# A change to a kernel

A Trainium2 kernel in raw Bass. Each change is traced through the code before it is run; then its result is given, and at the end why.

## The inputs

From the reference program:

~~~python
D_MODEL = 1024
BATCH = 1
SEQ = 256
DEPTH = 2
HEAD_DIM = 64
NORM_EPS = 1e-6
NEG = -1e30
N_EVEN = (DEPTH + 1) // 2
N_ODD = DEPTH // 2
A_HEADS = 8
A_PATTERNS = ((128, 1), (512, 4), (2048, 16))
A_WIDTH = A_HEADS * HEAD_DIM
B_HEADS = 8
B_Q_LORA = D_MODEL // 4
B_KV_LORA = D_MODEL // 8
B_NOPE = HEAD_DIM
B_ROPE = HEAD_DIM // 2
B_V = HEAD_DIM
B_QBLOCK = 128
ROPE_THETA = 10000.0
B_WIDTH = B_HEADS * B_V
IN_E_WIDTH = 3 * A_WIDTH + B_Q_LORA + B_KV_LORA + B_ROPE
MIX_E_WIDTH = A_WIDTH + B_WIDTH
C_HEADS = D_MODEL // HEAD_DIM
C_WIDTH = C_HEADS * HEAD_DIM
GRID_W = 64
NA_ROWS = 8
NA_COLS = 16
NA_KEY_COLS = 2 * NA_COLS
D_FF = ((8 * D_MODEL // 3 + 255) // 256) * 256
N_EXPERTS = 8
TOP_K = 2
D_FF_EXPERT = 7 * D_MODEL // 2
kernel_name = "hybrid_dilated_mla_natten_moe_encoder"
_drawn_inputs = setup_inputs
def setup_inputs(seed: int = 0) -> dict:
    key = jax.random.key(seed)
    keys = iter(jax.random.split(key, 32))
    f32 = jnp.float32
    def normal(shape, fan_in):
        return jax.random.normal(next(keys), shape, f32) * (fan_in ** -0.5)
    def gain(shape):
        return 1.0 + 0.05 * jax.random.normal(next(keys), shape, f32)
    return {
        "x": jax.random.normal(next(keys), (BATCH, SEQ, D_MODEL), f32),
        "ln_mix_e": gain((N_EVEN, D_MODEL)),
        "w_in_e": normal((N_EVEN, D_MODEL, IN_E_WIDTH), D_MODEL),
        "mla_q_norm": gain((N_EVEN, B_Q_LORA)),
        "mla_w_uq": normal((N_EVEN, B_Q_LORA, B_HEADS * (B_NOPE + B_ROPE)), B_Q_LORA),
        "mla_kv_norm": gain((N_EVEN, B_KV_LORA)),
        "mla_w_ukv": normal((N_EVEN, B_KV_LORA, B_HEADS * (B_NOPE + B_V)), B_KV_LORA),
        "w_out_e": normal((N_EVEN, MIX_E_WIDTH, D_MODEL), MIX_E_WIDTH),
        "ln_ffn_e": gain((N_EVEN, D_MODEL)),
        "ffn_w_gate": normal((N_EVEN, D_MODEL, D_FF), D_MODEL),
        "ffn_w_up": normal((N_EVEN, D_MODEL, D_FF), D_MODEL),
        "ffn_w_down": normal((N_EVEN, D_FF, D_MODEL), D_FF),
        "ln_mix_o": gain((N_ODD, D_MODEL)),
        "na_w_qkv": normal((N_ODD, D_MODEL, 3 * C_WIDTH), D_MODEL),
        "na_rpb": 0.1 * jax.random.normal(next(keys), (N_ODD, C_HEADS, 2 * NA_ROWS - 1, 2 * NA_COLS - 1), f32),
        "na_w_out": normal((N_ODD, C_WIDTH, D_MODEL), C_WIDTH),
        "ln_ffn_o": gain((N_ODD, D_MODEL)),
        "moe_router": normal((N_ODD, D_MODEL, N_EXPERTS), D_MODEL),
        "moe_w_gate": normal((N_ODD, N_EXPERTS, D_MODEL, D_FF_EXPERT), D_MODEL),
        "moe_w_up": normal((N_ODD, N_EXPERTS, D_MODEL, D_FF_EXPERT), D_MODEL),
        "moe_w_down": normal((N_ODD, N_EXPERTS, D_FF_EXPERT, D_MODEL), D_FF_EXPERT),
        "ln_final": gain((D_MODEL,)),
    }
def setup_inputs(seed=0):
    import zlib
    import numpy as np
    out = dict(_drawn_inputs(seed))
    spreads = {}
    factors = {'mla_q_norm': 4.611,
     'mla_kv_norm': 3.174,
     'ln_mix_o': 4.27,
     'na_rpb': 3.966,
     'ln_ffn_o': 3.456}
    for name, (base, spread) in spreads.items():
        noise = np.random.default_rng([zlib.crc32(name.encode()), seed]).standard_normal(out[name].shape)
        drawn = base * np.exp(spread * noise) if base else spread * noise
        out[name] = __import__('jax').numpy.asarray(drawn.astype(out[name].dtype))
    for name, factor in factors.items():
        out[name] = (out[name] * factor).astype(out[name].dtype)
    return out
~~~

## The kernel

This version passes the check below. Parts that the changes do not touch are left out, as marked.

~~~python
from contextlib import ExitStack
import numpy as np
import concourse.bass as bass
from concourse import mybir
ALU = mybir.AluOpType
ACT = mybir.ActivationFunctionType
F32 = mybir.dt.float32
F32R = mybir.dt.float32r
BF16 = mybir.dt.bfloat16
I32 = mybir.dt.int32
U32 = mybir.dt.uint32
AX_X = mybir.AxisListType.X
P = 128
D = 1024
SEQ = 256
T = SEQ // P
KD = D // P
HALF = 512
# ... lines 19 to 21 left out
AH, BH, CH = 8, 8, 16
A_W = AH * HD
# ... lines 24 to 26 left out
E, EFF = 8, 3584
GRID_W, NA_COLS = 64, 16
RPB_R, RPB_C = 15, 31
# ... lines 30 to 34 left out
MOE_STEPS = EFF // HALF
MOE_UNITS = 6 * MOE_STEPS
GAP = 20
U_IN = 0
U_OUT0 = U_IN + 8
U_FFN = U_OUT0 + 4
U_QKV = U_FFN + 3 * FFN_STEPS
U_OUT1 = U_QKV + 12
U_MOE = U_OUT1 + 4
IN_COLS = [(3 * A_W, QL), (3 * A_W + QL, KVL + ROPE)] + [(256 * i, 256) for i in range(6)]
X_TILES = {1: 0, 2: 4, 3: 8, 4: 12}
XN_ROWS = {"na": 2, 4: 4}
BY_HALF = (U_OUT0, U_OUT1)
# ... lines 48 to 53 stand in the diff
C_ID, C_TRI, C_IOTA, C_ONES = 1152, 1280, 1408, 1664
C_TOK, C_FREE = 1792, 1800
C_ALL = 1802
def constants():
    c = np.zeros((P, C_ALL), np.float32)
# ... lines 59 to 71 left out
    first = np.clip(col - NA_COLS // 2, 0, GRID_W - NA_COLS)
    key = np.arange(GRID_W)
    inside = (key[None] >= first[:, None]) & (key[None] < first[:, None] + NA_COLS)
# ... lines 75 to 84 left out
class Unit:
    def __init__(self, s, k=0):
        self.s, self.k = s, k
    def count(self, ahead=0):
        return self.k * RING + (self.s + 1 + ahead)
    def early(self, back):
        return isinstance(self.k, int) and self.s < back
    @property
    def raw(self):
        return self.s % RING
    @property
    def part(self):
        return self.s % PARTS
    def filled(self):
        return self.k * 16 + 16 * (self.s // RING + 1)
def trunk(nc, x, ln_mix_e, w_in_e, mla_q_norm, mla_w_uq, mla_kv_norm, mla_w_ukv, w_out_e,
          ln_ffn_e, ffn_w_gate, ffn_w_up, ffn_w_down, ln_mix_o, na_w_qkv, na_rpb, na_w_out,
          ln_ffn_o, moe_router, moe_w_gate, moe_w_up, moe_w_down, ln_final, gain_cols, tables, out):
    with ExitStack() as ctx:
# ... lines 104 to 111 left out
        xn = sb("xn", [P, T, D])
        t_hi = sb("t_hi", [P, KD, SEQ], F32R)
        t_lo = sb("t_lo", [P, KD, SEQ], F32R)
        h_hi = sb("h_hi", [P, 2, HALF], F32R)
# ... lines 116 to 121 left out
        router = sb("router", [P, KD, E])
# ... lines 123 to 132 left out
        banks = ctx.enter_context(nc.psum_tensor("banks", [P, 8, HALF], F32))
        ident = tab[:, C_ID:C_ID + P]
# ... lines 135 to 179 left out
        logits_t = hid[0:E, 0:SEQ]
        x_t = part_of(1024, 2048).rearrange("p (k s) -> p k s", k=KD)
# ... lines 182 to 187 left out
        logits = r[:, 0:16].rearrange("p (t e) -> p t e", t=T)
# ... lines 189 to 215 left out
        rstd = small[:, 6:8]
# ... lines 217 to 225 left out
        hi_done, lo_done, used = sem("hi_done"), sem("lo_done"), sem("used")
# ... lines 227 to 234 left out
        lt_mm, lt_out = sem("lt_mm"), sem("lt_out")
# ... lines 236 to 239 left out
        std_done, rstd_done, xn_ready = sem("std_done"), sem("rstd_done"), sem("xn_ready")
        t_mm, t_hi_done, t_lo_done = sem("t_mm"), sem("t_hi_done"), sem("t_lo_done")
# ... lines 242 to 246 left out
        s_mm, s_read, s_biased = sem("s_mm"), sem("s_read"), sem("s_biased")
# ... lines 248 to 264 left out
        route_step = sem("route_step")
# ... lines 266 to 283 left out
        def moe_sweep(eng, first, middle, edge, last, sweep, ahead=None):
# ... lines 285 to 299 left out
        def _(sp):
# ... lines 301 to 340 left out
            def first(base, sweep):
# ... lines 342 to 361 left out
            for t in range(T):
                sp.wait_ge(xn_ready, XN_ROWS[4] + t + 1)
                sp.dma_start(out[0, t * P:(t + 1) * P, :], xn[:, t, :]).then_inc(out_sent, 16)
            sp.wait_ge(out_sent, 16 * T)
        @block.scalar
        def _(act):
            act.dma_start(tab[:, C_ID:C_ID + P], tables[:, C_ID:C_ID + P]).then_inc(ident_in, 16)
            act.dma_start(gain_t[:], gain_cols.rearrange("p (n k) -> p n k", n=4)).then_inc(gain_in[0], 16)
            def hi(u, n=UNIT):
                act.wait_ge(raw_full[u.raw], u.filled())
                if not u.early(PARTS):
                    act.wait_ge(used, u.count(-PARTS))
                act.copy(w_hi[:, u.part, 0:n], raw[:, u.raw, 0:n]).then_inc(hi_done, 1)
            def warm(func):
                act.activation(warm_out.pop(), one, func)
            def norm_stats(n, after=None):
                warm(ACT.Sqrt)
                for t in range(T):
# ... lines 380 to 383 left out
                    act.activation(xn[:, t, :], xres[:, t, :], ACT.Square,
# ... lines 385 to 389 left out
            def turned_hi(q, n, bank):
                for i in range(4):
                    act.wait_ge(t_mm, 4 * q + i + 1)
                    for k in (2 * i, 2 * i + 1):
                        last = act.activation(t_hi[:, k, :], banks[:, bank + i, (k % 2) * SEQ:(k % 2 + 1) * SEQ],
                                              ACT.Copy, scale=gain_t[:, n, k:k + 1])
                    last.then_inc(t_hi_done, 1)
            def row_stats(n):
                for t in range(T):
                    act.activation(xn[:, t, :], xres[:, t, :], ACT.Square,
# ... lines 400 to 405 stand in the diff
                    act.copy(t_hi[:, 2 * i:2 * i + 2, :],
                             banks[:, i, :].rearrange("p (k s) -> p k s", k=2)).then_inc(t_hi_done, 1)
            act.wait_ge(tab_b, 1)
            warm(ACT.Sqrt)
            for t in range(T):
                act.wait_ge(x_in[t], 16)
                act.activation(xn[:, t, :], xres[:, t, :], ACT.Square,
                               accum_out=sums_sq[:, t:t + 1]).then_inc(ss_done, 1)
            act.wait_ge(gain_in[0], 16)
            for i in range(4):
                act.wait_ge(t_mm, i + 1)
                for k in (2 * i, 2 * i + 1):
                    last = act.activation(t_hi[:, k, :], banks[:, i, (k % 2) * SEQ:(k % 2 + 1) * SEQ], ACT.Copy,
                                          scale=gain_t[:, 0, k:k + 1])
                last.then_inc(t_hi_done, 1)
# ... lines 421 to 423 left out
                act.copy(w_hi[:, 0, cut], raw[:, 0, cut]).then_inc(w0_hi if i < 3 else hi_done, 1)
            act.wait_ge(ms_done, 2)
            act.activation(std[:], mean_sq[:], ACT.Sqrt).then_inc(std_done, 2)
            act.dma_start(router[:], moe_router[0].rearrange("(k p) n -> p k n", p=P)).then_inc(router_in, 16)
            in_dst = [ql[:], kl[:], None, None] + [ka_t[0][:, 2 * i:2 * i + 2, :] for i in range(2)] \
                + [va[:, :, 0:256], va[:, :, 256:512]]
            def queries(dst, i, src):
                for half in range(2):
                    rows_h = slice(HD * half, HD * half + HD)
                    last = act.copy(dst[rows_h, 2 * i:2 * i + 2, half, :], src[rows_h])
                return last
            def in_out(i):
                act.wait_ge(used, U_IN + i + 1)
# ... lines 437 to 439 left out
                elif i in (4, 5):
                    act.wait_ge(k_scaled, i - 3)
                    last = act.copy(in_dst[i], k_tmp_a[:, i - 4])
# ... lines 443 to 466 left out
            act.copy(r_row[:], banks[:, 3, 0:SEQ]).then_inc(row_out, 1)
            act.wait_ge(tables_in, 32)
            act.copy(mask_b[:], tab[:, C_MASK:C_MASK + GRID_W]).then_inc(tab_b, 1)
# ... lines 470 to 473 left out
            act.copy(kvn_t[:], banks[:, 1, 0:SEQ]).then_inc(lat_a, 1)
# ... lines 475 to 492 left out
            for h in range(BH):
                act.wait_ge(lat_p, 4 + h)
                act.copy(lat_t[0][h][0:BK, :], banks[0:BK, h % 4, :]).then_inc(lat_a, 1)
# ... lines 496 to 505 left out
            def prob_out(n):
# ... lines 507 to 511 left out
                act.copy(turned_c[n % 4] if n >= 16 else turned[n % 2], banks[:, T_BANK[n % 2], :]).then_inc(pt_out, 1)
# ... lines 513 to 529 left out
            act.copy(r_row[:], banks[:, 3, 0:SEQ]).then_inc(row_out, 1)
# ... lines 531 to 535 left out
            def ffn_act(j, jj):
# ... lines 537 to 539 left out
                act.copy(h_hi[:, jj, :], hid[:]).then_inc(h_hi_done, 1)
# ... lines 541 to 553 left out
            def qkv_out(i):
                act.wait_ge(used, U_QKV + i + 1)
# ... lines 556 to 560 left out
                elif i < 8:
                    act.wait_ge(k_scaled, 2 + i - 3)
                    last = act.copy(kc_t[0][i - 4], k_tmp_c[:, i - 4])
                else:
                    act.wait_ge(rstd_done, 6)
                    for t in range(T):
                        last = act.activation(vc[:, t, 256 * (i - 8):256 * (i - 8) + 256], src[:, t, :], ACT.Copy,
                                              scale=rstd[:, t:t + 1])
                last.then_inc(proj_out, 1)
            for i in range(9):
                hi(Unit(U_QKV + 3 + i))
                if i == 1:
                    act.wait_ge(row_mm, 3)
                    act.copy(r_row[:], banks[:, 3, 0:SEQ]).then_inc(row_out, 1)
# ... lines 575 to 580 left out
            hi(Unit(U_OUT1))
            qkv_out(10)
            hi(Unit(U_OUT1 + 1))
            prob_out(16)
            softmax(20, "neighbourhood", 4)
            prob_out(17)
            softmax(21, "neighbourhood", 5)
            qkv_out(11)
            hi(Unit(U_OUT1 + 2))
            for n in range(22, 16 + CH + 4):
# ... lines 591 to 604 stand in the diff
                act.activation(part_of(5120 + D * t, D), xres[:, t, :], ACT.Square, accum_out=sums_sq[:, t:t + 1]).then_inc(ss_done, 1)
            act.wait_ge(ms_done, 8)
            act.activation(std[:], mean_sq[:], ACT.Sqrt).then_inc(std_done, 2)
            warm(ACT.Exp)
            act.wait_ge(route_v, 2)
# ... lines 610 to 612 left out
            def gather_hi(v, sweep):
                for i in range(2):
                    act.wait_ge(gath_mm, (v - sweep) * 2 + (i - 1))
                    act.copy(t_hi[:, 4 * i:4 * i + 4, 0:P],
                             banks[:, 2 + i, :].rearrange("p (k s) -> p k s", k=4)).then_inc(gath_hi, 1)
            def first_hi(v):
                for i, b in enumerate(PAIR_BANK):
                    act.wait_ge(pair_mm, v // E * 4 + i + 1)
                    for k in range(2):
                        kk = 2 * i + k
                        last = act.activation(t_hi[:, kk, 0:P], banks[:, b, k * P:(k + 1) * P], ACT.Copy,
                                              scale=gain_t[:, 3, kk:kk + 1])
                    last.then_inc(pair_hi, 1)
            def silu(u, bank=4):
                act.wait_ge(used, u.count())
                act.activation(act_g[:], banks[:, bank, :], ACT.Silu, scale=rs_s[:]).then_inc(silu_done, 1)
            def hid_t_hi(s, slot=0):
                act.wait_ge(ht_mm, s + 1)
                act.copy(h_hi[:, slot, :], banks[:, 6, :]).then_inc(h_hi_done, 1)
            def comb_copy(v):
                act.wait_ge(comb_mm, v + 1)
                act.copy(comb[:], banks[:, 7, 0:SEQ]).then_inc(comb_out, 1)
            def y_scaled(u, v, sweep):
                act.wait_ge(used, u.count())
                act.wait_ge(slot_set, v - sweep + 1)
                act.wait_ge(add_done, v - sweep + 1)
                for c in range(2):
                    act.activation(y_tok[:, c * HALF:(c + 1) * HALF], banks[:, c, :], ACT.Copy,
                                   scale=gate_s[:]).then_inc(y_free, 1)
            def y_copy(u):
                act.wait_ge(used, u.count())
                for c in range(2):
                    act.copy(y_hi[:, c * HALF:(c + 1) * HALF], banks[:, c, :]).then_inc(y_out, 1)
# ... lines 646 to 653 left out
            def first(base, sweep):
# ... lines 655 to 715 left out
            for t in range(T):
                act.wait_ge(x_tile, X_TILES[4] + t + 1)
                act.activation(xn[:, t, :], xres[:, t, :], ACT.Square, accum_out=sums_sq[:, t:t + 1]).then_inc(ss_done, 1)
# ... lines 719 to 721 left out
        def _(dve):
# ... lines 723 to 726 left out
            def lo(u, n=UNIT):
                dve.wait_ge(hi_done, u.count())
                dve.tensor_tensor(w_lo[:, u.part, 0:n], raw[:, u.raw, 0:n],
                                  w_hi[:, u.part, 0:n].bitcast(F32), ALU.subtract).then_inc(lo_done, 1)
            def norm_apply(n, gain):
                for t in range(T):
# ... lines 733 to 737 left out
                    dve.reciprocal(rstd[:, col], std[:, col]).then_inc(rstd_done, 1)
                    dve.wait_ge(rstd_done, 2 * n + t + 1)
                    dve.wait_ge(gain_in[n], 16)
                    dve.scalar_tensor_tensor(out=xn[:, t, :], in0=xres[:, t, :], scalar=rstd[:, col],
                                             in1=gain_rows[gain], op0=ALU.mult, op1=ALU.mult).then_inc(xn_ready, 1)
            def turned_lo(q, n, bank):
                for i in range(4):
                    dve.wait_ge(t_hi_done, 4 * q + i + 1)
                    for k in (2 * i, 2 * i + 1):
                        last = dve.scalar_tensor_tensor(
                            out=t_lo[:, k, :], in0=banks[:, bank + i, (k % 2) * SEQ:(k % 2 + 1) * SEQ],
                            scalar=gain_t[:, n, k:k + 1], in1=t_hi[:, k, :].bitcast(F32),
                            op0=ALU.mult, op1=ALU.subtract)
                    last.then_inc(t_lo_done, 1)
            def row_factors(n):
                dve.wait_ge(ss_done, 2 * n + 2)
                dve.tensor_scalar(mean_sq[:], sums_sq[:], 1.0 / D, EPS, ALU.mult, ALU.add).then_inc(ms_done, 2)
                dve.wait_ge(std_done, 2 * n + 2)
                dve.reciprocal(rstd[:], std[:]).then_inc(rstd_done, 2)
                dve.wait_ge(rstd_done, 2 * n + 2)
                dve.tensor_scalar(rq[:], rstd[:], HD ** -0.5, None, ALU.mult)
# ... lines 759 to 764 stand in the diff
                    dve.tensor_tensor(t_lo[:, 2 * i:2 * i + 2, :],
                                      banks[:, i, :].rearrange("p (k s) -> p k s", k=2),
                                      t_hi[:, 2 * i:2 * i + 2, :].bitcast(F32), ALU.subtract).then_inc(t_lo_done, 1)
            dve.wait_ge(gain_in[0], 16)
            for i in range(4):
                dve.wait_ge(t_hi_done, i + 1)
                for k in (2 * i, 2 * i + 1):
                    last = dve.scalar_tensor_tensor(out=t_lo[:, k, :], in0=banks[:, i, (k % 2) * SEQ:(k % 2 + 1) * SEQ],
                                                    scalar=gain_t[:, 0, k:k + 1], in1=t_hi[:, k, :].bitcast(F32),
                                                    op0=ALU.mult, op1=ALU.subtract)
                last.then_inc(t_lo_done, 1)
                dve.wait_ge(w0_hi if i < 3 else hi_done, i + 1 if i < 3 else 1)
                cut = slice(i * UNIT // 4, (i + 1) * UNIT // 4)
                dve.tensor_tensor(w_lo[:, 0, cut], raw[:, 0, cut], w_hi[:, 0, cut].bitcast(F32),
                                  ALU.subtract).then_inc(w0_lo if i < 3 else lo_done, 1)
            dve.wait_ge(ss_done, 2)
            dve.tensor_scalar(mean_sq[:], sums_sq[:], 1.0 / D, EPS, ALU.mult, ALU.add).then_inc(ms_done, 2)
            dve.tensor_copy(ident_b[:], ident).then_inc(tab_b, 1)
            dve.wait_ge(std_done, 2)
            dve.reciprocal(rstd[:], std[:]).then_inc(rstd_done, 2)
            dve.wait_ge(rstd_done, 2)
            dve.tensor_scalar(rq[:], rstd[:], HD ** -0.5, None, ALU.mult)
            for t in range(T):
                last = dve.tensor_scalar(diag[:, t, :], ident, rstd[:, t:t + 1], None, ALU.mult)
# ... lines 789 to 791 left out
            def rest(dst, dst_hi, bank, n_out):
                dve.wait_ge(proj_out, n_out)
                dve.tensor_tensor(dst, banks[:, bank, :].rearrange("p (a b) -> p a b", a=2), dst_hi.bitcast(F32),
                                  ALU.subtract).then_inc(qk_rest, 1)
            def rest_queries(q, i, bank, n_out):
                dve.wait_ge(proj_out, n_out)
                src = banks[:, bank, :].rearrange("p (a b) -> p a b", a=2)
                for half in range(2):
                    rows_h = slice(HD * half, HD * half + HD)
                    hi_h, lo_h = (w[rows_h, 2 * i:2 * i + 2, half, :] for w in q)
                    last = dve.tensor_tensor(lo_h, src[rows_h], hi_h.bitcast(F32), ALU.subtract)
                last.then_inc(qk_rest, 1)
            def in_rest(i):
                if i < 4:
                    rest_queries(qa_t, i - 2, 4 + i % 4, i + 1)
                else:
                    c = slice(2 * (i - 4), 2 * (i - 4) + 2)
                    dve.wait_ge(proj_out, i + 1)
                    dve.tensor_tensor(ka_t[1][:, c, :], k_tmp_a[:, i - 4], ka_t[0][:, c, :].bitcast(F32),
                                      ALU.subtract).then_inc(qk_rest, 1)
            def k_scale(i):
                dve.wait_ge(used, U_IN + i + 1)
# ... lines 814 to 870 left out
            for h in range(BH):
                dve.wait_ge(lat_a, 6 + h)
                dve.tensor_tensor(lat_t[1][h][0:BK, :], banks[0:BK, h % 4, :], lat_t[0][h][0:BK, :].bitcast(F32),
                                  ALU.subtract).then_inc(lat_v, 1)
            def row_max(n, kind, h):
# ... lines 876 to 887 left out
                if kind == "dilated":
# ... lines 889 to 893 left out
                    last.then_inc(s_read, 1)
                else:
                    for t in range(T):
                        cut = slice(t * SEQ, (t + 1) * SEQ)
                        first = (2 - 2 * t) * RPB_C + GRID_W - 1
# ... lines 899 to 905 left out
                    last.then_inc(s_read, 1)
                dve.wait_ge(s_read, n + 1 if n < 16 else n + 1 - BH)
                dve.tensor_reduce(neg_max[:, b, :], prob[:, b, :].rearrange("p (t s) -> p t s", t=T), AX_X, ALU.max,
                                  negate=True).then_inc(max_ready, 1)
            def head_group(g, col):
# ... lines 911 to 914 left out
                for t in range(T):
                    dve.tensor_tensor(
                        xn[:, t, col:col + 512].rearrange("p (h c) -> p h c", h=8),
                        banks[:, 4 + t, :].rearrange("p (h c) -> p h c", h=8),
                        row_sum[:, t, c0:c0 + 8].unsqueeze(2).broadcast_to([P, 8, HD]),
                        ALU.mult).then_inc(xn_ready if g % 2 else heads_out, 1)
            for n in range(AH + BH):
                row_max(n, "dilated" if n < AH else "latent", n % 8)
                if n in (5, 9, 13):
                    lo(Unit(U_OUT0 + n // 4 - 1))
# ... lines 925 to 927 left out
            split_t_lo(1)
            def residual(bank, u):
                dve.wait_ge(used, u + 1)
                for t in range(T):
                    both = xres[:, t, :].rearrange("p (a b) -> p a b", a=2)
                    dve.tensor_tensor(both, both, banks[:, bank + 2 * t:bank + 2 * t + 2, :],
                                      ALU.add).then_inc(x_tile, 1)
            def residual_by_half(n, bank, u, factor=None):
                for c in range(2):
                    if c == 0:
                        dve.wait_ge(half_mm, n)
                    else:
# ... lines 940 to 946 stand in the diff
                            dve.scalar_tensor_tensor(out=cols, in0=out_half, scalar=factor[:, t:t + 1], in1=cols,
# ... lines 948 to 954 stand in the diff
            def ffn_dve(u_g, u_u, j, jj):
                dve.wait_ge(used, u_g.count())
                both = lambda w: w.rearrange("p (k s) -> p k s", k=2)
                dve.tensor_tensor(both(act_g), both(banks[:, 4 + 2 * jj, :]),
                                  r_row[:].unsqueeze(1).broadcast_to([P, 2, SEQ]), ALU.mult).then_inc(gate_scaled, 1)
                dve.wait_ge(silu_done, j + 1)
                dve.wait_ge(used, u_u.count())
                dve.tensor_tensor(hid[:], act_g[:], banks[:, 5 + 2 * jj, :], ALU.mult).then_inc(hid_done, 1)
                dve.wait_ge(h_hi_done, j + 1)
                dve.tensor_tensor(h_lo[:, jj, :], hid[:], h_hi[:, jj, :].bitcast(F32),
                                  ALU.subtract).then_inc(h_lo_done, 1)
            dve.wait_ge(row_out, 2)
            ffn_dve(Unit(U_FFN), Unit(U_FFN + 1), 0, 0)
            with dve.Fori(0, (FFN_STEPS - 1) // 2) as it:
                for jj in range(2):
                    for i in range(3):
                        lo(Unit(U_FFN + 3 + 3 * jj + i, it))
                    ffn_dve(Unit(U_FFN + 2 + 3 * jj, it), Unit(U_FFN + 3 + 3 * jj, it), it * 2 + (jj + 1),
# ... lines 973 to 979 stand in the diff
            def rest_keys(u):
                dve.wait_ge(proj_out, 12 + u + 1)
                dve.tensor_tensor(kc_t[1][u], k_tmp_c[:, u], kc_t[0][u].bitcast(F32), ALU.subtract).then_inc(qk_rest, 1)
            for i in range(8):
                lo(Unit(U_QKV + 3 + i))
                if i < 4:
                    rest_queries(qc_t, i, 4 + i % 4, 8 + i + 1)
                else:
                    dve.wait_ge(used, U_QKV + i + 1)
# ... lines 989 to 997 left out
            dve.tensor_copy(rank_b[:, 1, :], ones).then_inc(rank_in, 1)
            for n in range(16, 16 + CH):
                if n == 29:
                    head_group(2, 0)
# ... lines 1002 to 1012 stand in the diff
                                  ALU.subtract).then_inc(xn_lo_done, 1)
            dve.wait_ge(x_tile, X_TILES[4])
            for t in range(T):
                dve.tensor_copy(xn_split[0][:, t, :], xres[:, t, :]).then_inc(xn_hi_done, 1)
            x_lo(0)
            x_lo(1)
# ... lines 1019 to 1027 stand in the diff
            last.then_inc(route_step, 1)
            dve.wait_ge(route_step, 2)
            dve.wait_ge(std_done, 8)
            dve.reciprocal(rstd[:], std[:]).then_inc(rstd_done, 2)
            for t in range(T):
                dve.max_index(out=top_i[:, t, :], in_max=top_v[:, t, :], in_values=logits[:, t, :])
            dve.tensor_tensor(top_w[:, :, 0], top_v[:, :, 1], top_v[:, :, 0], ALU.subtract).then_inc(route_step, 1)
            dve.wait_ge(route_step, 3)
            dve.tensor_copy(top_f[:], top_i[:]).then_inc(route_step, 1)
            dve.wait_ge(route_step, 4)
            experts = tab[:, C_IOTA:C_IOTA + E].unsqueeze(1).unsqueeze(1).broadcast_to([P, T, 2, E])
            chosen = top_f[:, :, 0:2].unsqueeze(3).broadcast_to([P, T, 2, E])
            dve.tensor_tensor(one_ab[:], chosen, experts, ALU.is_equal).then_inc(route_step, 1)
            dve.wait_ge(route_step, 5)
# ... lines 1042 to 1044 left out
            dve.tensor_tensor(top_w[:, :, 0], top_w[:, :, 0], rstd[:], ALU.mult).then_inc(route_v, 1)
            dve.tensor_copy(token_in[:, :, 3:4], rstd[:].unsqueeze(2)).then_inc(rs_in, 1)
            dve.wait_ge(route_mm, 2)
            dve.wait_ge(route_m, 1)
            dve.scalar_tensor_tensor(out=place[:], in0=banks[:, 6, 0:16].rearrange("p (t e) -> p t e", t=T),
                                     scalar=1.0, in1=mask[:], op0=ALU.add, op1=ALU.mult).then_inc(route_step, 1)
            dve.wait_ge(route_step, 6)
# ... lines 1052 to 1057 left out
            dve.tensor_reduce(most, banks[:, 6, 16:24], AX_X, ALU.max).then_inc(route_step, 1)
            dve.wait_ge(route_a, 1)
            dve.tensor_scalar(top_w[:, :, 2], top_w[:, :, 1], 1.0, None, ALU.add).then_inc(route_step, 1)
            dve.wait_ge(route_step, 7)
            dve.tensor_copy(over[:], most).then_inc(over_set, 1)
            dve.wait_ge(route_step, 8)
            dve.reciprocal(top_w[:, :, 2], top_w[:, :, 2]).then_inc(route_step, 1)
            dve.wait_ge(route_step, 9)
            dve.tensor_tensor(top_w[:, :, 3], top_w[:, :, 1], top_w[:, :, 2], ALU.mult).then_inc(route_step, 1)
            dve.wait_ge(route_step, 10)
            for t in range(T):
                last = dve.tensor_scalar(gate[:, t, :], one_ab[:, t, 0, :], top_w[:, t, 2:3], None, ALU.mult)
            last.then_inc(route_step, 1)
            dve.wait_ge(route_step, 11)
# ... lines 1072 to 1075 left out
            def gather_lo(v, sweep):
                for i in range(2):
                    dve.wait_ge(gath_hi, (v - sweep) * 2 + (i - 1))
                    dve.tensor_tensor(t_lo[:, 4 * i:4 * i + 4, 0:P],
                                      banks[:, 2 + i, :].rearrange("p (k s) -> p k s", k=4),
                                      t_hi[:, 4 * i:4 * i + 4, 0:P].bitcast(F32), ALU.subtract).then_inc(gath_lo, 1)
# ... lines 1082 to 1100 left out
            def hid_t_lo(s, slot=0):
                dve.wait_ge(h_hi_done, s + (FFN_STEPS + 1))
                dve.tensor_tensor(h_lo[:, slot, :], banks[:, 6, :], h_hi[:, slot, :].bitcast(F32),
                                  ALU.subtract).then_inc(h_lo_done, 1)
# ... lines 1105 to 1119 left out
            def y_split(v):
                for c in range(2):
                    cols = slice(c * HALF, (c + 1) * HALF)
                    dve.wait_ge(y_out, v * 2 + (c + 1))
                    dve.tensor_tensor(y_lo[:, cols], banks[:, c, :], y_hi[:, cols].bitcast(F32),
                                      ALU.subtract).then_inc(y_rest, 1)
# ... lines 1126 to 1146 left out
            def first(base, sweep):
# ... lines 1148 to 1215 left out
        def _(pe):
            def three(out, a_hi, a_lo, b_hi, b_lo, start, stop):
                pe.matmul(out, a_hi, b_hi, start=start, stop=False)
                pe.matmul(out, a_lo, b_hi, start=False, stop=False)
                return pe.matmul(out, a_hi, b_lo, start=False, stop=stop)
# ... lines 1221 to 1223 left out
            def transpose_xn(q, before):
                for t in range(T):
                    pe.wait_ge(xn_ready, before + t + 1)
                    for i in range(4):
                        for k in range(2):
                            c = (2 * i + k) * P
                            last = pe.transpose(banks[:, i, (2 * k + t) * P:(2 * k + t + 1) * P],
                                                xn[:, t, c:c + P], ident)
                        if t == T - 1:
                            last.then_inc(t_mm, 1)
            def columns(u, bank, n, transposed, split=None):
                pe.wait_ge(lo_done, u.count())
                hi_w, lo_w = unit_parts(u, KD, n)
                for m in range(2):
                    cut = slice(m * P, (m + 1) * P)
                    dst = banks[:, bank, m * 256:m * 256 + (256 if transposed else n)]
                    for k in range(KD):
                        if split is not None and m == 0 and k % 2 == 0:
                            pe.wait_ge(t_lo_done, 4 * split + k // 2 + 1)
                        if transposed:
                            last = three(dst, hi_w[:, k, cut], lo_w[:, k, cut], t_hi[:, k, :], t_lo[:, k, :],
                                         k == 0, k == KD - 1)
                        else:
                            last = three(dst, t_hi[:, k, cut], t_lo[:, k, cut], hi_w[:, k, :], lo_w[:, k, :],
                                         k == 0, k == KD - 1)
                return last
            def rows(u, bank, lhs_hi, lhs_lo, n_t, start, stop):
                pe.wait_ge(lo_done, u.count())
                hi_w, lo_w = unit_parts(u, 2, D)
                for i in range(2):
# ... lines 1254 to 1260 stand in the diff
                pe.wait_ge(lo_done, u.count())
                hi_w, lo_w = unit_parts(u, 2, D)
                for c in range(2):
# ... lines 1264 to 1270 stand in the diff
                last.then_inc(used, 1)
            def turn_x(n, bank):
                for c in range(2):
                    for t in range(T):
                        pe.wait_ge(x_tile, 4 * (n - 1) + 2 * c + t + 1)
                        for k in range(4):
                            kk = 4 * c + k
                            last = pe.transpose(banks[:, bank + kk // 2, (2 * (kk % 2) + t) * P:(2 * (kk % 2) + t + 1) * P],
                                                xres[:, t, kk * P:(kk + 1) * P], ident)
                            if t == T - 1 and k % 2 == 1:
                                last.then_inc(t_mm, 1)
            def keep_busy(bank, n):
                for _ in range(n):
                    pe.matmul(banks[:, bank, :].rearrange("p (r c) -> p r c", r=4), ident_b[:],
# ... lines 1285 to 1290 left out
            for t in range(T):
                pe.wait_ge(x_in[t], 16)
                for i in range(4):
                    for k in range(2):
                        c = (2 * i + k) * P
                        last = pe.transpose(banks[:, i, (2 * k + t) * P:(2 * k + t + 1) * P], xres[:, t, c:c + P], ident)
                    if t == T - 1:
                        last.then_inc(t_mm, 1)
            def first_columns():
                hi_w, lo_w = unit_parts(Unit(0), KD, QL)
                for k in range(KD):
                    if k % 2 == 0:
                        pe.wait_ge(w0_lo if k < 6 else lo_done, k // 2 + 1 if k < 6 else 1)
                        pe.wait_ge(t_lo_done, k // 2 + 1)
                    for m in range(2):
                        cut = slice(m * P, (m + 1) * P)
                        last = three(banks[:, 4 + 3 * m, 0:QL], t_hi[:, k, cut], t_lo[:, k, cut],
                                     hi_w[:, k, :], lo_w[:, k, :], k == 0, k == KD - 1)
                last.then_inc(used, 1)
# ... lines 1310 to 1315 left out
            def in_proj(i):
# ... lines 1317 to 1322 left out
                columns(Unit(i), 4 + i % 4, IN_COLS[i][1], 2 <= i < 6).then_inc(used, 1)
# ... lines 1324 to 1361 left out
            def scores(n, kind, h):
                b = S_BANK[n % 4]
                if n >= 4:
                    if n - 4 < AH:
                        pe.wait_ge(s_read, n - 3)
                    elif n - 4 < AH + BH:
                        pe.wait_ge(exp_done, n - 3)
                    else:
                        pe.wait_ge(s_read, n - 3 - BH)
# ... lines 1371 to 1384 left out
                for t in range(T):
# ... lines 1386 to 1389 left out
                    last = three(dst, *(w[:, h // 2, h % 2, t * P:(t + 1) * P] for w in q),
                                 *k, kind == "dilated", True)
                last.then_inc(s_mm, 1)
            def turn_probs(n):
# ... lines 1394 to 1397 left out
                for k in range(2):
                    for t in range(T):
                        last = pe.transpose(banks[:, T_BANK[n % 2], (2 * k + t) * P:(2 * k + t + 1) * P],
                                            prob[:, b, t * SEQ + k * P:t * SEQ + (k + 1) * P], ident)
# ... lines 1402 to 1417 left out
            for n in range(AH + BH + 4):
                if n < AH + BH:
                    scores(n, "dilated" if n < AH else "latent", n % 8)
                if 2 <= n < AH + BH + 2:
                    turn_probs(n - 2)
                if n >= 4:
# ... lines 1424 to 1437 stand in the diff
                columns(u_g, 4 + 2 * jj, 256, True, split).then_inc(used, 1)
                if split is not None:
                    spread_rows(2)
                columns(u_u, 5 + 2 * jj, 256, True).then_inc(used, 1)
# ... lines 1442 to 1448 stand in the diff
                                 zero_b[:].unsqueeze(1).broadcast_to([P, 4, P]), start=True, stop=False)
            ffn_gate_up(Unit(U_FFN), Unit(U_FFN + 1), 0, 0, 2)
            pe.wait_ge(tab_b, 3)
            pe.wait_ge(row_out, 2)
            for b in range(4):
                clear(b)
            with pe.Fori(0, (FFN_STEPS - 1) // 2) as it:
                for jj in range(2):
                    ffn_gate_up(Unit(U_FFN + 2 + 3 * jj, it), Unit(U_FFN + 3 + 3 * jj, it), it * 2 + (jj + 1),
                                (jj + 1) % 2)
# ... lines 1459 to 1465 stand in the diff
                if i >= 4:
                    pe.wait_ge(proj_out, 8 + i - 3)
                    pe.wait_ge(qk_rest, 4 + i - 3)
                columns(Unit(U_QKV + i), 4 + i % 4, 256, True, 3 if i == 0 else None).then_inc(used, 1)
                if i == 1:
                    spread_rows(3)
            def value_unit(u):
# ... lines 1473 to 1476 left out
                columns(Unit(U_QKV + 8 + u), 4 + u % 2, 256, False).then_inc(used, 1)
# ... lines 1478 to 1498 left out
            turn_probs(19)
            for n in range(7, CH + 6):
                if n < CH:
                    na_scores(n)
# ... lines 1503 to 1521 stand in the diff
            pe.wait_ge(rank_in, 1)
            tri_b, ones_b = rank_b[:, 0, :], rank_b[:, 1, :]
            pe.matmul(banks[:, 6, 0:E], tri_b, mask_m[:, 0, :], start=True, stop=True)
            pe.matmul(banks[:, 6, E:2 * E], tri_b, mask_m[:, 1, :], start=True, stop=False)
# ... lines 1526 to 1529 left out
            def gather(v, sweep):
                pe.wait_ge(pick_ready, sweep + 1)
                for k in range(KD):
# ... lines 1533 to 1546 left out
            def turn_rows(g):
                pe.wait_ge(x_tok_in, g * 16 + 16)
                for k in range(KD):
                    last = pe.transpose(banks[:, 2 + k // 4, (k % 4) * P:(k % 4 + 1) * P],
                                        x_tok[:, k * P:(k + 1) * P], ident)
                    if k % 4 == 3:
                        last.then_inc(gath_mm, 1)
            def gate_up(base, units, gathered=None, bank=4, between=None, slot=None):
                for i in range(4):
                    if slot is not None and i == 2:
                        slots(slot)
                    if between is not None and i == 2:
                        turn_hid(between)
                    u = unit_of(base, *units[i])
                    pe.wait_ge(lo_done, u.count())
                    hi_w, lo_w = unit_parts(u, 4, HALF)
                    for k in range(4):
# ... lines 1564 to 1566 left out
                        last = three(banks[:, bank + i // 2, :], t_hi[:, kk, 0:P], t_lo[:, kk, 0:P],
                                     hi_w[:, k, :], lo_w[:, k, :], kk == 0, kk == KD - 1)
                    last.then_inc(used, 1)
            def moe_down(base, units, s, start=False, stop=False, which=(0, 1), slot=0):
                pe.wait_ge(h_hi_done, s + (FFN_STEPS + 1))
# ... lines 1572 to 1578 stand in the diff
                pe.wait_ge(hid_done, s + (FFN_STEPS + 1))
                for k in range(4):
                    last = pe.transpose(banks[:, 6, k * P:(k + 1) * P], hid[:, k * P:(k + 1) * P], ident)
                last.then_inc(ht_mm, 1)
            def turn_pick(v):
                pe.wait_ge(pickc_ready, v + 1)
                pe.wait_ge(y_add, v * 4 + 1)
                for t in range(T):
                    last = pe.transpose(banks[:, 7, t * P:(t + 1) * P], pick_c[:, t, :], ident)
                last.then_inc(comb_mm, 1)
            def scatter(v, s):
# ... lines 1590 to 1592 left out
                for i, (t, c) in enumerate(((0, 0), (1, 0), (0, 1), (1, 1))):
                    if t == 0:
                        pe.wait_ge(y_rest, v * 2 + (c + 1))
                    cols = slice(c * HALF, (c + 1) * HALF)
                    dst, lhs = banks[:, SCAT_BANK[i], :], comb[:, t * P:(t + 1) * P]
                    pe.matmul(dst, lhs, y_hi[:, cols], start=True, stop=False)
                    pe.matmul(dst, lhs, y_lo[:, cols], start=False, stop=True).then_inc(scat_mm, 1)
# ... lines 1600 to 1606 left out
            def first(base, sweep):
# ... lines 1608 to 1612 left out
                gate_up(base, [(0, i, 0) for i in range(4)], sweep * E, slot=sweep * E)
                gate_up(base, [(0, 4 + i, 0) for i in range(4)], bank=2, between=s)
# ... lines 1615 to 1631 left out
            def last(e, base, sweep):
                v = e + sweep * E
                s = v * MOE_STEPS + (MOE_STEPS - 1)
                units = [(e, 38 + i, 0) for i in range(2)]
# ... lines 1636 to 1651 left out
        def _(pool):
# ... lines 1653 to 1673 left out
            for h in range(AH):
# ... lines 1675 to 1678 left out
                if h >= len(bias_a):
                    pool.wait_ge(s_read, h - len(bias_a) + 1)
# ... lines 1681 to 1684 left out
            pool.wait_ge(bias_ready, AH)
            pool.wait_ge(used, U_IN + 8)
# ... lines 1687 to 1690 left out
            pool.wait_ge(s_mm, AH + BH)
            zeros(slice(AH // 2, CH // 2))
            pool.wait_ge(q_zero, 2)
            pool.wait_ge(s_read, AH + CH)
# ... lines 1695 to 1722 left out
            def experts(sweep):
# ... lines 1724 to 1738 left out
                if not sweep:
                    pool.wait_ge(gain_in[3], 16)
                    for t in range(T):
                        pool.tensor_tensor(xn[:, t, :], xres[:, t, :], gain_rows[1], ALU.mult).then_inc(xg_ready, 1)
                    for t in range(T):
                        pool.wait_ge(xg_ready, t + 1)
                        pool.dma_start(rows_d[t * P:(t + 1) * P, :], xn[:, t, :]).then_inc(rows_out, 16)
# ... lines 1746 to 1785 left out
~~~

## The check

Each version is built for the chip and then run in the instruction-level simulator with its race detector on. The run must end, and the outputs must be finite and agree with the reference within bounds. A version can fail by a data race, a semaphore race, a deadlock, NaN or inf, wrong values, a read of memory that it has not written, or a refusal by the build. The simulator fills memory that was never written with NaN and refuses most reads of bytes that still belong to an earlier tile.

## Change 1, to the kernel above

~~~diff
--- before.py
+++ after.py
@@ -48,6 +48,7 @@
 S_BANK, T_BANK = (0, 1, 2, 7), (3, 6)
 SCAT_BANK = (6, 7, 2, 3)
 PAIR_BANK = (2, 3, 0, 1)
+OUT_BANK = {U_OUT0: (4, 5, 6, 7), U_OUT1: (0, 1, 2, 7)}
 C_DIST, C_LNC = 0, 512
 C_COS, C_SIN = 1024, 1056
 C_MASK = 1088
@@ -400,6 +401,12 @@
                                    accum_out=sums_sq[:, t:t + 1]).then_inc(ss_done, 1)
                 act.wait_ge(ms_done, 2 * n + 2)
                 act.activation(std[:], mean_sq[:], ACT.Sqrt).then_inc(std_done, 2)
+            def split_group_hi(q, g, bank):
+                for i in range(2):
+                    c = 4 * g + 2 * i
+                    act.wait_ge(t_mm, 4 * q + 2 * g + i + 1)
+                    act.copy(t_hi[:, c:c + 2, :],
+                             banks[:, bank[i], :].rearrange("p (k s) -> p k s", k=2)).then_inc(t_hi_done, 1)
             def split_t_hi(q):
                 for i in range(4):
                     act.wait_ge(t_mm, 4 * q + i + 1)
@@ -591,14 +598,16 @@
                 prob_out(n - 4)
                 if n < 16 + CH:
                     softmax(n, "neighbourhood", n - 16)
-            split_t_hi(4)
+                if n == 16 + CH + 2:
+                    split_group_hi(4, 0, (0, 1))
+            split_group_hi(4, 1, (3, 6))
             for i in range(3):
                 hi(Unit(U_OUT1 + 3 + i))
             warm(ACT.Sqrt)
             for i in range(4):
                 act.wait_ge(t_mm, 20 + i + 1)
                 for k in (2 * i, 2 * i + 1):
-                    last = act.activation(x_t[:, k, :], banks[:, i, (k % 2) * SEQ:(k % 2 + 1) * SEQ], ACT.Copy,
+                    last = act.activation(x_t[:, k, :], banks[:, 3 + i, (k % 2) * SEQ:(k % 2 + 1) * SEQ], ACT.Copy,
                                           scale=gain_t[:, 3, k:k + 1])
                 last.then_inc(t_hi_done, 1)
             for t in range(T):
@@ -759,6 +768,12 @@
                 for t in range(T):
                     last = dve.tensor_scalar(diag[:, t, :], ident, rstd[:, t:t + 1], None, ALU.mult)
                 last.then_inc(diag_ready, 1)
+            def split_group_lo(q, g, bank):
+                for i in range(2):
+                    c = 4 * g + 2 * i
+                    dve.wait_ge(t_hi_done, 4 * q + 2 * g + i + 1)
+                    dve.tensor_tensor(t_lo[:, c:c + 2, :], banks[:, bank[i], :].rearrange("p (k s) -> p k s", k=2),
+                                      t_hi[:, c:c + 2, :].bitcast(F32), ALU.subtract).then_inc(t_lo_done, 1)
             def split_t_lo(q):
                 for i in range(4):
                     dve.wait_ge(t_hi_done, 4 * q + i + 1)
@@ -940,7 +955,7 @@
                         dve.wait_ge(used, u + 1)
                     for t in range(T):
                         cols = xres[:, t, c * HALF:(c + 1) * HALF]
-                        out_half = banks[:, bank + 2 * t + c, :]
+                        out_half = banks[:, bank[2 * t + c], :]
                         if factor is None:
                             dve.tensor_tensor(cols, cols, out_half, ALU.add).then_inc(x_tile, 1)
                         else:
@@ -948,7 +963,7 @@
                                                      op0=ALU.mult, op1=ALU.add).then_inc(x_tile, 1)
             for i in range(3):
                 lo(Unit(U_OUT0 + 3 + i))
-            residual_by_half(1, 4, U_OUT0 + 3)
+            residual_by_half(1, OUT_BANK[U_OUT0], U_OUT0 + 3)
             turned_lo(2, 1, 0)
             row_factors(1)
             lo(Unit(U_FFN + 2))
@@ -973,7 +988,7 @@
                             (jj + 1) % 2)
             lo(Unit(U_QKV))
             lo(Unit(U_QKV + 1))
-            residual_by_half(2, 0, U_FFN + 32, rstd)
+            residual_by_half(2, range(4), U_FFN + 32, rstd)
             turned_lo(3, 2, 4)
             row_factors(2)
             lo(Unit(U_QKV + 2))
@@ -1002,11 +1017,12 @@
                 row_max(n, "neighbourhood", n - 16)
                 if n in (19, 21, 22):
                     lo(Unit(U_OUT1 + (19, 21, 22).index(n)))
+            split_group_lo(4, 0, (0, 1))
             head_group(3, 512)
-            split_t_lo(4)
+            split_group_lo(4, 1, (3, 6))
             for i in range(3):
                 lo(Unit(U_OUT1 + 3 + i))
-            residual_by_half(3, 4, U_OUT1 + 3)
+            residual_by_half(3, OUT_BANK[U_OUT1], U_OUT1 + 3)
             def x_lo(t):
                 dve.wait_ge(xn_hi_done, t + 1)
                 dve.tensor_tensor(xn_split[1][:, t, :], xres[:, t, :], xn_split[0][:, t, :].bitcast(F32),
@@ -1019,9 +1035,9 @@
             dve.wait_ge(ss_done, 8)
             dve.tensor_scalar(mean_sq[:], sums_sq[:], 1.0 / D, EPS, ALU.mult, ALU.add).then_inc(ms_done, 2)
             dve.wait_ge(lt_mm, 1)
-            dve.tensor_copy(logits_t, banks[0:E, 4, 0:SEQ]).then_inc(lt_out, 1)
+            dve.tensor_copy(logits_t, banks[0:E, 0, 0:SEQ]).then_inc(lt_out, 1)
             dve.wait_ge(route_mm, 1)
-            dve.tensor_copy(logits[:], banks[:, 5, 0:T * E].rearrange("p (t e) -> p t e", t=T)).then_inc(route_step, 1)
+            dve.tensor_copy(logits[:], banks[:, 1, 0:T * E].rearrange("p (t e) -> p t e", t=T)).then_inc(route_step, 1)
             dve.wait_ge(route_step, 1)
             for t in range(T):
                 last = dve.max(out=top_v[:, t, :], in_=logits[:, t, :])
@@ -1254,7 +1270,7 @@
                     for t in range(n_t):
                         for c in range(2):
                             cols = slice(c * HALF, (c + 1) * HALF)
-                            last = three(banks[:, bank + 2 * t + c, :], lhs_hi(i, t), lhs_lo(i, t),
+                            last = three(banks[:, bank[2 * t + c], :], lhs_hi(i, t), lhs_lo(i, t),
                                          hi_w[:, i, cols], lo_w[:, i, cols], start and i == 0, stop and i == 1)
                 return last
             def rows_by_half(u, bank, lhs_hi, lhs_lo):
@@ -1264,7 +1280,7 @@
                     cols = slice(c * HALF, (c + 1) * HALF)
                     for i in range(2):
                         for t in range(T):
-                            last = three(banks[:, bank + 2 * t + c, :], lhs_hi(i, t), lhs_lo(i, t),
+                            last = three(banks[:, bank[2 * t + c], :], lhs_hi(i, t), lhs_lo(i, t),
                                          hi_w[:, i, cols], lo_w[:, i, cols], False, i == 1)
                     if c == 0:
                         last.then_inc(half_mm, 1)
@@ -1424,14 +1440,22 @@
                     m = n - 4
                     values(m, (lambda k: va[:, k, m * HD:(m + 1) * HD]) if m < AH else (lambda k: vb[:, k, m - AH, :]))
             transpose_xn(1, 0)
-            def out_proj(first, q):
-                for i in range(4):
+            def turn_group(g, bank):
+                for i in range(2):
+                    for k in range(2):
+                        for t in range(T):
+                            c = g * HALF + (2 * i + k) * P
+                            last = pe.transpose(banks[:, bank[i], (2 * k + t) * P:(2 * k + t + 1) * P],
+                                                xn[:, t, c:c + P], ident)
+                    last.then_inc(t_mm, 1)
+            def out_proj(first, q, units=range(4)):
+                for i in units:
                     pe.wait_ge(t_lo_done, 4 * q + i + 1)
                     lhs = [lambda k, t, w=w: w[:, 2 * i + k, t * P:(t + 1) * P] for w in (t_hi, t_lo)]
                     if i == 3 and first in BY_HALF:
-                        rows_by_half(Unit(first + i), 4, *lhs)
+                        rows_by_half(Unit(first + i), OUT_BANK[first], *lhs)
                     else:
-                        rows(Unit(first + i), 4, *lhs, T, i == 0, i == 3).then_inc(used, 1)
+                        rows(Unit(first + i), OUT_BANK[first], *lhs, T, i == 0, i == 3).then_inc(used, 1)
             out_proj(U_OUT0, 1)
             turn_x(1, 0)
             def ffn_gate_up(u_g, u_u, j, jj, split=None):
@@ -1442,7 +1466,7 @@
             def ffn_down(u, j, jj, stop=False):
                 pe.wait_ge(h_hi_done, j + 1)
                 pe.wait_ge(h_lo_done, j + 1)
-                rows(u, 0, lambda k, t: h_hi[:, jj, k * SEQ + t * P:k * SEQ + (t + 1) * P],
+                rows(u, range(4), lambda k, t: h_hi[:, jj, k * SEQ + t * P:k * SEQ + (t + 1) * P],
                      lambda k, t: h_lo[:, jj, k * SEQ + t * P:k * SEQ + (t + 1) * P], T, False, stop).then_inc(used, 1)
             def clear(bank):
                 return pe.matmul(banks[:, bank, :].rearrange("p (r c) -> p r c", r=4), zero_b[:],
@@ -1459,7 +1483,7 @@
                     ffn_down(Unit(U_FFN + 4 + 3 * jj, it), it * 2 + jj, jj)
             pe.wait_ge(h_hi_done, FFN_STEPS)
             pe.wait_ge(h_lo_done, FFN_STEPS)
-            rows_by_half(Unit(U_FFN + 32), 0, lambda k, t: h_hi[:, 0, k * SEQ + t * P:k * SEQ + (t + 1) * P],
+            rows_by_half(Unit(U_FFN + 32), range(4), lambda k, t: h_hi[:, 0, k * SEQ + t * P:k * SEQ + (t + 1) * P],
                          lambda k, t: h_lo[:, 0, k * SEQ + t * P:k * SEQ + (t + 1) * P])
             turn_x(2, 4)
             for i in range(8):
@@ -1503,19 +1527,26 @@
                 na_values(n - 6)
                 if n < CH + 3:
                     turn_probs(16 + n - 3)
-            transpose_xn(4, XN_ROWS["na"])
-            out_proj(U_OUT1, 4)
-            turn_x(3, 0)
+                if n == CH:
+                    pe.wait_ge(s_read, AH + CH - 2)
+                    turn_group(0, (0, 1))
+            pe.wait_ge(s_read, AH + CH)
+            pe.wait_ge(t_lo_done, 4 * 4 + 2)
+            out_proj(U_OUT1, 4, (0,))
+            pe.wait_ge(xn_ready, XN_ROWS["na"] + T)
+            turn_group(1, (3, 6))
+            out_proj(U_OUT1, 4, (1, 2, 3))
+            turn_x(3, 3)
             pe.wait_ge(router_in, 16)
             for k in range(KD):
                 if k % 2 == 0:
                     pe.wait_ge(t_hi_done, 20 + k // 2 + 1)
-                last = pe.matmul(banks[0:E, 4, 0:SEQ], router[:, k, :], x_t[:, k, :], start=(k == 0), stop=(k == KD - 1))
+                last = pe.matmul(banks[0:E, 0, 0:SEQ], router[:, k, :], x_t[:, k, :], start=(k == 0), stop=(k == KD - 1))
             last.then_inc(lt_mm, 1)
             keep_busy(7, 3)
             pe.wait_ge(lt_out, 1)
             for t in range(T):
-                last = pe.transpose(banks[:, 5, t * E:(t + 1) * E], logits_t[:, t * P:(t + 1) * P], ident[0:E, 0:E])
+                last = pe.transpose(banks[:, 1, t * E:(t + 1) * E], logits_t[:, t * P:(t + 1) * P], ident[0:E, 0:E])
             last.then_inc(route_mm, 1)
             keep_busy(7, 8)
             pe.wait_ge(route_v, 1)
@@ -1572,7 +1603,7 @@
                 pe.wait_ge(h_lo_done, s + (FFN_STEPS + 1))
                 for i in which:
                     u = unit_of(base, *units[i])
-                    rows(u, 0, lambda k, t: h_hi[:, slot, (2 * i + k) * P:(2 * i + k + 1) * P],
+                    rows(u, range(4), lambda k, t: h_hi[:, slot, (2 * i + k) * P:(2 * i + k + 1) * P],
                          lambda k, t: h_lo[:, slot, (2 * i + k) * P:(2 * i + k + 1) * P], 1, start and i == 0,
                          stop and i == 1).then_inc(used, 1)
             def turn_hid(s):
~~~

### Trace

1. Hunks in order.
- `OUT_BANK` names four banks per output projection: (4,5,6,7) and (0,1,2,7).
- ACT gains `split_group_hi` (t_mm, t_hi, t_hi_done). It is called at loop trip `n == 16 + CH + 2` with banks (0,1) and after the loop with (3,6). The `x_t` copies read banks `3 + i`.
- DVE gains `split_group_lo` (t_hi_done, t_lo, t_lo_done), called before and after `head_group(3, 512)`. `residual_by_half` indexes a bank sequence. The logits reads move from banks 4 and 5 to 0 and 1.
- PE `rows` and `rows_by_half` index `bank[2 * t + c]`. `turn_group` and `out_proj(..., units)` are new, FFN and MoE callers pass `range(4)`, `turn_x(3, 3)` uses banks 3 to 6, and the router uses banks 0 and 1.

2. Names and shapes. `OUT_BANK` stands after `U_OUT1`. `bank[2 * t + c]` takes Python integers 0 to 3, so `range(4)` gives the old FFN banks 0 to 3. With n_t = 1 in MoE it gives banks 0 and 1, as before. U_OUT0 gets 4 to 7, as before. `residual(bank, u)` keeps integer arithmetic, and its printed body is untouched. Any call of `rows` in left-out lines is not visible.

3. Do the counts agree? t_mm before the odd layer: 4 at the start, 4 from `transpose_xn(1, 0)`, 4 each from `turn_x(1, 0)` and `turn_x(2, 4)`, so 16. `turn_group(0)` makes 17 and 18, `turn_group(1)` makes 19 and 20, and `turn_x(3, 3)` makes 21 to 24. ACT waits `4 * q + 2 * g + i + 1`: 17, 18, then 19, 20, then `20 + i + 1`. DVE's t_hi_done waits are the same numbers, and t_lo_done ends at 20. All agree.

4. Layout. For g = 1, i = 1, k = 0, t = 1: source column 512 + 256 = 768 (chunk 6), bank 6, columns 128 to 255. The split writes `c = 4 + 2 = 6`, with the bank viewed as k by 256. That is chunk 6, second token tile. `out_proj` unit 3 takes chunks 6 and 7. Correct.

5. Are xn columns 0 to 511 ready at PE trip n = 16, where only `s_read` is waited on? DVE runs `head_group(2, 0)` at n = 29, just before `row_max(29)`. That row_max waits `s_read >= n + 1 - BH` = 22 after its own increment, so 22 = `AH + CH - 2` is posted by a DVE instruction behind the head group's multiplies. The skill's TensorE and PSUM pages call the VectorE queue strict FIFO, and its VectorE page says the next op does not start until the pipe empties, though that drain is no visibility fence for a same-engine read. Here the reader is PE, and one bias pass of row_max lies between the writes and the increment. The multiplies also increment heads_out; whether `na_values(8)`, which overwrites the banks they read, waits for it stands in left-out lines. The 22 orders the read on its own.

6. Are banks 0 and 1 free at that point? Scores sit in `S_BANK[n % 4]`: n = 28 in bank 0, 29 in bank 1, 30 in bank 2, 31 in bank 7. Reuse by a neighbourhood score from n = 20 on waits only `s_read >= n - 3 - BH`, so s_read marks the bank read. Score 29 is count 22, which covers both. All sixteen na_scores were issued by PE trip 15, so none follows. Other PE work in trips 16 to 21 goes to T_BANK 3 and 6 and to the value banks 4 and 5. No clash with ACT and DVE reading 0 and 1; on each bank DVE waits for ACT's t_hi_done.

7. Is t_hi or t_lo still read by the value units `columns(Unit(U_QKV + 8 + u), ...)`? ACT ran `qkv_out(11)` before its loop, and that waits `used >= U_QKV + 12`. The group split comes later in ACT order, and DVE's t_lo write follows t_hi_done. Closed.

8. Is there a cycle around the early split?
- PE trip 16 needs s_read 22, which `turn_probs(29)` already depends on through softmax(29).
- PE then goes on to turn_probs(30) at trip 17 and turn_probs(31) at 18.
- ACT at n = 34 does `prob_out(30)`, needing trip 17, then the split, needing t_mm 18 from trip 16. It then does prob_out(31).
- DVE finishes row_max(31), waits t_hi_done 18, then `head_group(3, 512)`, which needs na_values(15), hence prob_out(31), hence ACT past the split.
- PE trips 17 to 21 wait on no t_lo_done.

Every arrow runs backwards in time, so no cycle appears in the printed lines.

9. After the loop PE waits `s_read >= 24`, freeing banks 2 and 7, and `t_lo_done >= 18`, meaning both split reads of banks 0 and 1 are over. Unit 0 then writes 0, 1, 2, 7 with start on its first matmul in each bank. Its weights: ACT's hi stands before `qkv_out(10)`, and `lo` runs at DVE n = 19. Later, `hi(U_OUT1 + 3)` may need an earlier `used`. ACT reaches it after `split_group_hi(4, 1)`, which needs turn_group(1), and unit 0 is ahead of that on PE without needing unit 3's weights. No loop.

10. `turn_group(1, (3, 6))` waits `xn_ready >= 4`: groups 1 and 3 give two each. That count follows na_values(15), which consumes `turned_c[31 % 4]`, so ACT has copied turn_probs 30 and 31 out of banks 3 and 6. Between turn_group(1) and the units, PE touches only 0, 1, 2, 7. Bank 7 sees no `keep_busy` between the accumulating units in the printed lines.

11. Residual: c = 0 reads banks 0 and 2 after half_mm while PE writes 1 and 7. c = 1 reads 1 and 7 while turn_x writes 3 and 4. No two engines share a bank.

12. `turn_x(3, 3)` writes 3 to 6. Banks 3 and 6 were read by t_lo_done 19 and 20, awaited by units 2 and 3. Banks 4 and 5 were read by head_group(3), awaited through xn_ready 4.

13. Router: its matmul writes bank 0 after PE awaited x_tile up to 12, so DVE has read all residual banks, including 1 and 7 (`keep_busy(7, 3)`). The bank 1 transposes follow lt_out. Bank 6 rank matmuls follow t_hi_done 24, so ACT is done with 3 to 6. Later writes to bank 1 come after `route_v`, which DVE posts behind its logits read.

14. Weighing. No fault was met. The riskiest new access is `turn_group(0, (0, 1))` inside the loop, reading half of xn and overwriting score banks; `pe.wait_ge(s_read, AH + CH - 2)` closes both. What remains is the left-out bodies of na_values, head_group and the MoE stages. The forecast is that the check will be passed.

Verdict before the run: it passes the check (chance of passing: 86 in 100).

### Result

The version passed the check.

## Why change 1 passed

A near version failed with a data race:

~~~text
PsumBankConflict: PSUM bank conflict (core 0): PE WRITE(banks) and the earlier DVE READ(banks) both use PSUM bank 1, partitions 0-31, and nothing orders them: the earlier instruction is DVE instruction #310 and engine PE is only synchronized with DVE instructions through #309.
Prior Instruction I-2579 : DVE TensorTensor wait:S[t_hi_done]>=18 out=[dt.float32r@t_lo_set+512:[[2048, 128], [1, 512]]] in=[dt.float32@banks_set+512:[[4096, 128], [1, 512]], dt.float32@t_hi_set+512:[[2048, 128], [1, 512]]] op=AluOpType.subtract  update:S[t_lo_done]++1
[cut]
~~~

From that version to this one:

~~~diff
--- before.py
+++ after.py
@@ -1532,4 +1532,5 @@
                     turn_group(0, (0, 1))
             pe.wait_ge(s_read, AH + CH)
+            pe.wait_ge(t_lo_done, 4 * 4 + 2)
             out_proj(U_OUT1, 4, (0,))
             pe.wait_ge(xn_ready, XN_ROWS["na"] + T)
~~~

It holds because of one added wait. The odd output projection now uses banks (0, 1, 2, 7), and banks 0 and 1 also hold the early `turn_group(0, (0, 1))` transposes, which ACT and then DVE read.

`out_proj(U_OUT1, 4, (0,))` itself waits only `4 * q + i + 1` = 17. That is the first `split_group_lo` increment, for bank 0. But unit 0's `rows` writes every bank in `bank[2 * t + c]`: 0, then 1, then 2 and 7. Bank 1 is read by the second split, whose increment is 18. `pe.wait_ge(t_lo_done, 4 * 4 + 2)` supplies 18.

The near version lacks only that line. Its message names DVE #310, a subtract that waits `t_hi_done` >= 18, reads bank 1 and increments `t_lo_done`; PE was synchronized only through #309, likely the bank 0 split. The later `pe.wait_ge(xn_ready, XN_ROWS["na"] + T)` stands after unit 0, and `s_read` was met before DVE's split.

The deciding rule is in the message and on the PSUM page: accesses by two engines to one bank and quadrant must be ordered. The page says the hardware raises an error rather than stalls; the near version on a chip is not run.

The trace in hindsight. The forecast was right. Step 9 decided it: "`t_lo_done >= 18`, meaning both split reads of banks 0 and 1 are over"; the near version's message confirms that this wait is needed. Step 14 ranked `turn_group(0, (0, 1))` and `s_read` as riskiest without noting that unit 0's own wait reaches only 17. Steps 5, 6, 8 and 10 lean partly on left-out code: the bodies of `na_values` and `head_group` and the first `na_scores` calls. The pass leaves no simulator failure from those doubts; it settles nothing about a chip."}

To carry over. When an accumulation is moved into banks that another engine is still reading, count the wait against every bank the first unit writes, not only against the operand chunks it reads.
